# A change to a kernel

A Trainium2 kernel in Tile. Each change is traced through the code before it is run; then its result is given, and at the end why.

## The inputs

From the reference program:

~~~python
D_MODEL = 2048
BATCH = 1
SEQ = 256
DEPTH = 1
CHUNK = 64
Q_BLOCK = 128
PLE_DIM = 256
NORM_EPS = 1e-6
RW_HEADS = 16
RW_HEAD_DIM = 64
RW_WIDTH = RW_HEADS * RW_HEAD_DIM
RW_DECAY_LORA = 64
RW_A_LORA = 64
RW_GATE_LORA = 160
RW_GN_EPS = 64e-5
RW_COLS = 3 * RW_WIDTH + RW_DECAY_LORA + RW_A_LORA + RW_GATE_LORA
RW_SPLITS = (RW_WIDTH, 2 * RW_WIDTH, 3 * RW_WIDTH, 3 * RW_WIDTH + RW_DECAY_LORA, 3 * RW_WIDTH + RW_DECAY_LORA + RW_A_LORA)
MLA_HEADS = 8
MLA_Q_RANK = 512
MLA_KV_RANK = 512
MLA_NOPE = 128
MLA_ROPE = 64
MLA_V = 128
MLA_COLS = MLA_Q_RANK + MLA_KV_RANK + MLA_ROPE
ROPE_BASE = 10000.0
GATE_COLS = 2 * D_MODEL
IN_COLS = RW_COLS + MLA_COLS + GATE_COLS
D_FF = 5632
CONV_W = 3
kernel_name = 'hybrid_rwkv7_mla_convffn_block'
~~~

The reference program's inputs, by name, type and shape:

~~~text
x: float32 [1, 256, 2048]
p: float32 [1, 1, 256, 256]
positions: int32 [1, 256]
pre_mix_norm: float32 [1, 2048]
w_in: float32 [1, 2048, 8544]
rw_mu: float32 [1, 3360]
rw_w0: float32 [1, 1024]
rw_w2: float32 [1, 64, 1024]
rw_a0: float32 [1, 1024]
rw_a2: float32 [1, 64, 1024]
rw_g2: float32 [1, 160, 1024]
rw_k_k: float32 [1, 1024]
rw_k_a: float32 [1, 1024]
rw_r_k: float32 [1, 16, 64]
rw_lnx_w: float32 [1, 1024]
rw_lnx_b: float32 [1, 1024]
mla_q_norm: float32 [1, 512]
mla_w_q_up: float32 [1, 512, 1536]
mla_kv_norm: float32 [1, 512]
mla_w_kv_up: float32 [1, 512, 2048]
w_branch_rw: float32 [1, 1024, 2048]
w_branch_mla: float32 [1, 1024, 2048]
w_out: float32 [1, 2048, 2048]
post_mix_norm: float32 [1, 2048]
pre_ffn_norm: float32 [1, 2048]
w_up: float32 [1, 2048, 11264]
conv_w: float32 [1, 3, 11264]
conv_b: float32 [1, 11264]
w_down: float32 [1, 5632, 2048]
post_ffn_norm: float32 [1, 2048]
w_ple: float32 [1, 256, 2048]
w_ple_gate: float32 [1, 2048, 2048]
ple_norm: float32 [1, 2048]
~~~

## The kernel

This version passes the check below. Parts that the changes do not touch are left out, as marked.

~~~python
from contextlib import ExitStack, nullcontext
from itertools import chain
import numpy as np
import concourse.bass as bass
import concourse.tile as tile
from concourse import mybir
F32 = mybir.dt.float32
F32R = mybir.dt.float32r
I32 = mybir.dt.int32
AF = mybir.ActivationFunctionType
ALU = mybir.AluOpType
AX = mybir.AxisListType
PSUM = bass.MemoryType.PSUM
P = 128
T = 256
D = 2048
KB = D // P
C = 64
NCH = T // C
NPAIR = 8
NFF = 44
WC = 1024
NH = 8
DS = float(np.exp(-0.5))
STEP, CHUNK, SUB = 2.4, 2.8, 1.56
NONE, READY, FREE, HOLD, AHEAD, TAIL = 0, 2, 3, 5, 6, 7
INV_FREQ = [1.0, 0.7498942017555237, 0.5623413324356079, 0.4216965138912201, 0.3162277638912201, 0.23713737726211548,
            0.17782793939113617, 0.1333521455526352, 0.10000000149011612, 0.0749894231557846, 0.05623413249850273,
            0.04216964915394783, 0.03162277489900589, 0.023713737726211548, 0.017782794311642647, 0.013335213996469975,
            0.009999999776482582, 0.007498942315578461, 0.005623413249850273, 0.0042169648222625256,
            0.003162277629598975, 0.0023713738191872835, 0.0017782794311642647, 0.0013335214462131262,
            0.0010000000474974513, 0.0007498941849917173, 0.000562341301701963, 0.0004216965171508491,
            0.0003162277571391314, 0.00023713737027719617, 0.00017782794020604342, 0.0001333521504420787]
_VEC = [("g_pre", 16), ("g_ffn", 16), ("mu", 27), ("w0", 8), ("a0", 8), ("k_k", 8), ("k_a", 8), ("r_k", 8),
        ("lnx_w", 8), ("lnx_b", 8), ("q_norm", 4), ("kv_norm", 4), ("cw0", 88), ("cw1", 88), ("cw2", 88), ("cb", 88)]
VO, _n = {}, 0
for _k, _w in _VEC:
    VO[_k] = _n
    _n += _w
NV = _n
_CST = [("ident", 128), ("bones", 128), ("gmask", 128), ("lm", 32), ("m16", 4), ("m32", 2), ("i16", 16),
        ("smask", 256), ("hsel", 2)]
_CSM = [("ones", 2), ("amask", 384), ("freq", 1)]
# ... lines 44 to 51 left out
NM = _n
def _consts():
    c, mc = np.zeros((128, NC_), np.float32), np.zeros((128, NM), np.float32)
    def put(k, a):
        d, o = (c, CO) if k in CO else (mc, MO)
        d[:, o[k]:o[k] + a.shape[1]] = a
    i = np.arange(128)
# ... lines 59 to 75 left out
    put("freq", np.tile(np.array(INV_FREQ, np.float32), 4)[:, None])
    return c, mc
_TWO_PI = 2.0 * np.pi
def _bits(v, n):
    m, e = np.frexp(v)
    return float(np.ldexp(np.floor(m * 2 ** n), e - n))
# ... lines 82 to 85 left out
MAGIC = 12582912.0
PIMAX = 3.1415925
def hybrid_block(tc, A):
# ... lines 89 to 95 left out
    cp = es.enter_context(tc.tile_pool(name="cp", bufs=1))
    cst = cp.tile([P, NC_], F32, name="cst")
    vec = cp.tile([P, NV], F32, name="vec")
    def V(k, i=0, n=1):
        return vec[:, VO[k] + i:VO[k] + i + n]
    def K(k, i=0, n=128):
        return cst[:, CO[k] + i:CO[k] + i + n]
    st = cp.tile([P, 64], F32, name="st")
    sp = es.enter_context(tc.tile_pool(name="sp", bufs=4))
    wp = es.enter_context(tc.tile_pool(name="wp", bufs=2))
    nch = [0]
    def wchunk(ap, k, keep=None):
        nch[0] += 1
        h, l = [], []
        with tc.high_priority(None if nch[0] > 8 else 0):
            raw = wp.tile([P, WC], F32, name="raw", bufs=3)
            nc.sync.dma_start(raw[:], ap)
            for c in range(0, WC, 512):
                if keep is None:
                    hi = wp.tile([P, 512], F32R, name="hi", bufs=5)
                    lo = wp.tile([P, 512], F32R, name="lo", bufs=5)
                else:
                    hi, lo = keep(c // 512)
                nc.scalar.copy(hi[:], raw[:, c:c + 512])
# ... lines 120 to 122 left out
        def cols(s):
            def at(i, c, n):
                c += i * (WC // k)
                return s[c // 512][:, c % 512:c % 512 + n]
            return at
        return cols(h), cols(l)
    def split(hi, lo, src):
        act(hi, src, AF.Copy)
        tt(out=lo, in0=src, in1=hi.bitcast(F32), op=ALU.subtract)
    def fm(ps, parts, cols, first, last):
        for x, (hi, lo, mov) in enumerate(parts):
            for i in range(len(mov)):
                for c, col in enumerate(cols):
                    mm(ps[:, c, :], hi(i, col, P), mov[i][2], start=first and x == 0 and i == 0, stop=False)
        for x, (hi, lo, mov) in enumerate(parts):
            for i in range(len(mov)):
                for c, col in enumerate(cols):
                    mm(ps[:, c, 0:T], lo(i, col, P), mov[i][0], start=False,
                       stop=last and x == len(parts) - 1 and i == len(mov) - 1)
    def fm3(ps, hi, lo, cols, mov, first, last):
        n, m = len(mov), len(cols)
        for i in range(n):
            for c, col in enumerate(cols):
                f, l = first and c == 0 and i == 0, last and c == m - 1 and i == n - 1
                mm(ps[:, c, :], hi(i, col, P), mov[i][:, 0:T], start=f, stop=False)
                mm(ps[:, c, :], hi(i, col, P), mov[i][:, T:2 * T], start=False, stop=False)
                mm(ps[:, c, :], lo(i, col, P), mov[i][:, 0:T], start=False, stop=l)
            yield 1
    def tm(ps, hi, lo, sta, first, last, tok=(0, 1)):
        n = len(sta)
        for i in range(n):
            f, l = first and i == 0, last and i == n - 1
            for t in tok:
                h, x = sta[i][:, t * P:t * P + P], sta[i][:, T + t * P:T + t * P + P]
                for g, b in enumerate(ps[t]):
                    mm(b[:], h, hi(i, g * 512, 512), start=f, stop=False)
                for g, b in enumerate(ps[t]):
                    mm(b[:], h, lo(i, g * 512, 512), start=False, stop=False)
                for g, b in enumerate(ps[t]):
                    mm(b[:], x, hi(i, g * 512, 512), start=False, stop=l)
    RA, RB = 1.681914091, 0.703952253
    def rsqrt(dst, v, w):
        t, p = w
        ts(out=dst.bitcast(I32), in0=v.bitcast(I32), scalar1=-0.5, scalar2=float(0x5F1FFFF9), op0=ALU.mult, op1=ALU.add)
        if dst.shape[1] == 1:
            ts(out=t, in0=dst, scalar1=dst, scalar2=v, op0=ALU.mult, op1=ALU.mult)
        else:
            tt(out=t, in0=dst, in1=dst, op=ALU.mult)
            tt(out=t, in0=t, in1=v, op=ALU.mult)
        stt(out=dst, in0=t, scalar=-RA / RB, in1=dst, op0=ALU.add, op1=ALU.mult)
        if dst.shape[1] == 1:
            ts(out=t, in0=dst, scalar1=dst, scalar2=v, op0=ALU.mult, op1=ALU.mult)
        else:
            tt(out=t, in0=dst, in1=dst, op=ALU.mult)
            tt(out=t, in0=t, in1=v, op=ALU.mult)
        ts(out=p, in0=t, scalar1=-0.375 * RB ** 5, scalar2=1.25 * RB ** 3, op0=ALU.mult, op1=ALU.add)
        tt(out=p, in0=p, in1=t, op=ALU.mult)
        stt(out=dst, in0=p, scalar=-1.875 * RB, in1=dst, op0=ALU.add, op1=ALU.mult)
    def rstd_col(dst, ss, n):
        v = sp.tile([P, 6], F32, name="rv")
        w = dst.shape[1]
        ts(out=v[:, 0:w], in0=ss, scalar1=1.0 / n, scalar2=1e-6, op0=ALU.mult, op1=ALU.add)
        rsqrt(dst, v[:, 0:w], (v[:, 2:2 + w], v[:, 4:4 + w]))
    def to_fm(ptile, dst, rows, gain, kbs):
        for k in range(kbs[0], kbs[1], 2):
            ps = ptile("tr")
            for kb in (k, k + 1):
                o = ps[:, (kb - k) * T:(kb - k) * T + T]
                for t in range(2):
                    nc.tensor.transpose(o[:, t * P:t * P + P], rows[:, t, kb * P:kb * P + P], ident)
                if gain is not None:
                    g = V(gain, kb)
                    a = act(dst[kb][0], o, AF.Copy, scale=g)
                    v = stt(out=dst[kb][1], in0=o, scalar=g, in1=dst[kb][0].bitcast(F32),
                            op0=ALU.mult, op1=ALU.subtract)
            if gain is None:
                o = ps[:].rearrange("p (k t) -> p k t", k=2)
                hi, lo = (two(dst[k][x], dst[k + 1][x]) for x in range(2))
# ... lines 201 to 205 left out
    big = es.enter_context(tc.tile_pool(name="big", bufs=1))
    def act_tile(nm, o=0):
        t = big.tile([P, KB * 2 * T + 128], F32R, name=nm, tag="act")
        return [(t[:, x:x + T], t[:, x + T:x + 2 * T], t[:, x:x + 2 * T]) for x in range(o, o + KB * 2 * T, 2 * T)]
    def two(a, b):
        return bass.AP(a.tensor, a.offset, [a.ap[0], [b.offset - a.offset, 2], a.ap[1]])
    def row_tile(nm, s, shape=None, dt=F32):
        return big.tile(shape or [P, 2, D], dt, name=nm, tag=f"row{s}")
    def y_tile(nm):
        return row_tile(nm, 1, [P, 16 * T + 128], F32R)[:, 8:8 + 16 * T].rearrange("p (b t) -> p b t", b=8)
    uT = act_tile("uT", 8)
    psd = esp.enter_context(tc.tile_pool(name="psd", bufs=4, space=PSUM))
    pss = esp.enter_context(tc.tile_pool(name="pss", bufs=2, space=PSUM))
    nsm = [0]
    def small(nm, par=None):
        if par is None:
            par = nsm[0] % 2
            nsm[0] += 1
        return pss.tile([P, 512], F32, name=nm, tag=f"s{par}")
    xT = row_tile("xT", 0, [P, KB, T])
    def x_load(eng, kb, n):
        eng.dma_start(xT[:, kb:kb + n, :], A["xT"][kb // 4].rearrange("p (k t) -> p k t", k=4)[:, kb % 4:kb % 4 + n, :])
    def x_split(kb):
        g = V("g_pre", kb)
        act(uT[kb][0], xT[:, kb, :], AF.Copy, scale=g)
        stt(out=uT[kb][1], in0=xT[:, kb, :], scalar=g, in1=uT[kb][0].bitcast(F32),
            op0=ALU.mult, op1=ALU.subtract)
    def x_part(q):
        x_load(nc.sync, 4 * q, 4)
        for kb in range(4 * q, 4 * q + 4):
            x_split(kb)
    xn = row_tile("xn", 1)
    xr = A["x"].rearrange("(t p) d -> p t d", p=P)
    def stat_part(i):
        t, c = i // 2, slice(i % 2 * 1024, i % 2 * 1024 + 1024)
        x = xn[:, t, c]
        nc.sync.dma_start(x, xr[:, t, c])
        act(x, x, AF.Square, accum_out=st[:, i:i + 1])
    umov = [b[2] for b in uT]
    es_z = ExitStack()
    zp = es_z.enter_context(tc.tile_pool(name="zp", bufs=2, side="right"))
    es_e = ExitStack()
    mp = es_e.enter_context(tc.tile_pool(name="mp", bufs=1))
    mp.tile([P, 8], F32, name="off")
    def e1(nm, shape=None, dt=F32):
        return mp.tile(shape or [P, T], dt, name=nm, tag="e1", bufs=5)
    def e2(nm, shape=None, dt=F32):
        return mp.tile(shape or [P, 2 * T], dt, name=nm, tag="e2", bufs=17)
    def dense(mov, chunks, kc, ahead=None, cols=(0, P)):
        ps = psd.tile([P, 2, T], F32, name="d")
        n = len(chunks)
        for q, ap in enumerate(chunks):
            if ahead is not None:
                ahead(q)
            hi, lo = early.pop() if early else wchunk(ap, kc)
            yield from fm3(ps, hi, lo, cols, mov[kc * q:kc * q + kc], q == 0, q == n - 1)
        return ps
    def win_duo(i, ahead=None):
        return dense(umov, [A["w_in"][i, q] for q in range(4)], 4, ahead)
    def run(g):
        while True:
            try:
                next(g)
            except StopIteration as e:
                return e.value
    def weave(chains, work, units):
        due = 0.0
        while chains:
            chains = [g for g in chains if next(g, None) is not None]
            due += units
            while due >= 1.0:
                due -= 1.0
                next(work, None)
    def evac(out, ps, **k):
        with tc.high_priority():
            act(out, ps, AF.Copy, **k)
    def rw_mix(ps, i, dst, nb=2):
        with tc.high_priority():
            for c in range(nb):
                act(dst[:, c, :], ps[:, c, :], AF.Copy, scale=omu[:, i + c:i + c + 1])
                stt(out=dst[:, c, 1:T], in0=ps[:, c, 0:T - 1], scalar=V("mu", i + c), in1=dst[:, c, 1:T],
                    op0=ALU.mult, op1=ALU.add)
    def scaled(out, ps, nb=2):
        evac(out, ps)
        tt(out=out, in0=out, in1=rsb[:].unsqueeze(1).to_broadcast([P, nb, T]), op=ALU.mult)
    def bcast(col, dst):
        rb = e1("rb", [P, 2, P])
        for t in range(2):
            act(rb[:, t, :], col[:, t:t + 1].to_broadcast([P, P]), AF.Copy)
        rs = small("rs")
        for t in range(2):
            nc.tensor.transpose(rs[:, t * P:t * P + P], rb[:, t, :], ident)
        if dst is None:
            return rs[:, 0:T]
        act(dst, rs[:, 0:T], AF.Copy)
    def latent(duos):
        z = [e2("lat", [P, 2, T]) for h in range(2)]
        pq = small("ssq")
        for h in range(2):
# ... lines 305 to 307 left out
            for t in range(2):
                for c in range(2):
                    f = h == 0 and t == 0 and c == 0
                    mm(pq[:, 2 * t:2 * t + 2], sq[:, c, t * P:t * P + P], KM("ones", 2), start=f,
                       stop=h == 1 and t == 1 and c == 1)
        return z, pq
    def latent_norm(z, pq, gain):
        s2 = sp.tile([P, 2], F32, name="s2")
        ss = sp.tile([P, 2], F32, name="ss")
# ... lines 317 to 332 left out
    for _ in range(9):
        mm(pw[:, 0:P], warm[:, 0:P], warm[:, 0:P], start=True, stop=True)
    raw = wp.tile([P, WC], F32, name="raw", bufs=3)
# ... lines 336 to 345 left out
    for c in range(2):
        x_split(c)
        hi = wp.tile([P, 512], F32R, name="hi", bufs=5)
        lo = wp.tile([P, 512], F32R, name="lo", bufs=5)
# ... lines 350 to 355 left out
    cm = mp.tile([P, NM], F32, name="cm")
    def KM(k, n=128, i=0):
        return cm[:, MO[k] + i:MO[k] + i + n]
    def first(q):
        if q:
            x_part(q)
    pos_i = e1("pos_i", dt=I32)
    def second(q):
        if q == 0:
            nc.sync.dma_start(cst[:, 0:P], A["cst"][:, 0:P])
        elif q == 1:
            nc.sync.dma_start(pos_i[:], A["positions"].partition_broadcast(P))
        elif q == 3:
            stat_part(0)
    def third(q):
        if q == 0:
            nc.sync.dma_start(cm[:], A["cm"])
        elif q % 2:
            stat_part(1 + q // 2)
    def fourth(q):
        if q == 0:
            nc.sync.dma_start(vec[:, KB:], A["vec"][:, KB:])
        elif q == 1:
            stat_part(3)
        elif q == 2:
            nc.sync.dma_start(cst[:, P:NC_], A["cst"][:, P:NC_])
    def by_turns(gens, n):
        out = {}
        while len(out) < len(gens):
            for g in gens:
                for _ in range(n):
                    if g not in out:
                        try:
                            next(g)
                        except StopIteration as e:
                            out[g] = e.value
        return [out[g] for g in gens]
# ... lines 393 to 396 left out
    cosT = mp.tile([P, T], F32, name="cosT")
    sinT = mp.tile([P, T], F32, name="sinT")
# ... lines 399 to 401 left out
    def reduce_by(dst, src, period, shift):
        nt = e1("nt")
        ts(out=nt[:], in0=src, scalar1=1.0 / (_TWO_PI * period), scalar2=shift, op0=ALU.mult, op1=ALU.add)
        ts(out=nt[:], in0=nt[:], scalar1=MAGIC, scalar2=None, op0=ALU.add)
        ts(out=nt[:], in0=nt[:], scalar1=MAGIC, scalar2=None, op0=ALU.subtract)
        for i, c in enumerate((PI1, PI2, PI3, PI4)):
            stt(out=dst, in0=nt[:], scalar=-c * period, in1=src if i == 0 else dst, op0=ALU.mult, op1=ALU.add)
    reduce_by(ang[:], ang[:], 16384.0, 0.0)
    red = e1("red")
# ... lines 411 to 418 left out
    hw0 = cp.tile([P, 8], F32, name="hw0")
    ha0 = cp.tile([P, 8], F32, name="ha0")
    oka = cp.tile([P, 8], F32, name="oka")
# ... lines 422 to 424 left out
    omu = cp.tile([P, 27], F32, name="omu")
# ... lines 426 to 431 left out
    LM = zp.tile([P, 7, T], F32R, name="LM", bufs=1)
    akv = latent(lat[2:4])
    ps = run(dense(umov, [A["w_in1"][q] for q in range(2)], 8, cols=(0,)))
    rsb = mp.tile([P, T], F32, name="rsb")
# ... lines 436 to 448 left out
    zz = [[zp.tile([P, 2, T], F32, name="z0")], [], [], []]
# ... lines 450 to 464 left out
    Q = [slice(32 * i, 32 * i + 32) for i in range(4)]
    for i in (0, 2):
        ts(out=sinT[Q[i]], in0=sinT[Q[i]], scalar1=-1.0, scalar2=None, op0=ALU.mult)
    kpe = [mp.tile([P, T], F32, name=f"kpe{i}") for i in range(2)]
# ... lines 469 to 478 left out
    def up2(ap, lat):
        ps = yield from dense(lat, [ap], 4)
        o = e2("upo", [P, 2, T])
        evac(o[:], ps[:])
        return o
    def u_part(q):
        for kb in range(4 * q, 4 * q + 4):
            stt(out=xT[:, kb, :], in0=xT[:, kb, :], scalar=V("g_pre", kb), in1=rsb[:], op0=ALU.mult, op1=ALU.mult)
        for kb in range(4 * q, 4 * q + 4, 2):
            split(*(two(uT[kb][x], uT[kb + 1][x]) for x in range(2)), xT[:, kb:kb + 2, :])
    qp = []
    for j in range(2):
# ... lines 491 to 495 left out
        a = mp.tile([P, 2, T], F32, name=f"qp{j}")
# ... lines 497 to 501 left out
    for g in range(2):
        pv = [[psd.tile([P, 512], F32, name=f"dv{t}", tag="d")] for t in range(2)]
# ... lines 504 to 510 left out
    SC = float(192.0 ** -0.5)
    mix = row_tile("mix", 0, [P, KB, T])
    ymla = y_tile("ymla")
    def attention(h, q, k):
        pr = []
        for qi in range(2):
            n = P * (qi + 1)
            ps = small("sc")
            mm(ps[:, 0:n], q[:, qi * P:qi * P + P], k[:, 0:n], start=True, stop=False)
            mm(ps[:, 0:n], qp[h // 2][:, qi * P:qi * P + P], kpe[h % 2][:, 0:n], start=False, stop=True)
            yield 1
            s = e1("s")
            stt(out=s[:, 0:n], in0=ps[:, 0:n], scalar=SC, in1=KM("amask", n, P * qi), op0=ALU.mult, op1=ALU.add)
            m = mp.tile([P, 4], F32, name="m", bufs=4)
# ... lines 525 to 542 left out
        v1 = vt[2 + h // 4][:, (h % 4) * P:(h % 4) * P + P]
        mm(po[:, 0:T], v0, pT[:, 0:T], start=True, stop=False)
        mm(po[:, P:T], v1, pT[:, T:T + P], start=False, stop=True)
        split(ymla[:, h, 0:T], ymla[:, h, T:2 * T], po[:, 0:T])
    def rw_in(q, zz, blocks=range(3)):
        for b in blocks:
            ps = yield from win_duo(5 + 3 * q + b)
            z = zp.tile([P, 2, T], F32, name=f"z{b}")
            rw_mix(ps, 3 + 8 * b + 2 * q, z[:])
            zz.append(z)
    rw0 = chain(rw_in(0, zz[0], (1, 2)), rw_in(1, zz[1], (0,)))
    qk = []
    def qk_up(g):
        q = yield from up2(A["w_q"][g], cq)
        k = yield from up2(A["w_kv"][g], ckv)
        qk.append((q, k))
    run(qk_up(0))
    for g in range(4):
        def work(g=g):
            if g < 3:
                yield from qk_up(g + 1)
            for _ in range(12):
                next(rw0, None)
                yield 1
# ... lines 567 to 571 left out
    def branch_mla(j):
        pb = yield from dense(ym, [A["w_bm"][j, q] for q in range(2)], 4)
        evac(mix[:, 2 * j:2 * j + 2, :], pb[:], scale=0.5)
# ... lines 575 to 577 left out
    ep = es_e.enter_context(tc.tile_pool(name="ep", bufs=1))
    Xbs, krs = [[ep.tile([P, NCH, 2, C], F32, name=f"{nm}{i}") for i in range(2)] for nm in ("Xb", "kb")]
    for n in Xbs + krs:
        nc.gpsimd.memset(n[:], 0.0)
    rp16 = ep.tile([P, 16, 2 * NCH * 16], F32, name="rp16")
    nc.gpsimd.memset(rp16[:, 15, :], 1.0)
    def bc(ap, n):
        return ap.unsqueeze(1).to_broadcast([P, n, P])
    def rw_pair(J, j, k, r, v):
        par = j % 2
        def e1(nm, shape=None, dt=F32):
            return ep.tile(shape or [P, T], dt, name=nm, tag=f"e1{par}", bufs=7)
        def e2(nm, shape=None, dt=F32):
            return ep.tile(shape or [P, 2 * T], dt, name=nm, tag=f"e2{par}", bufs=3)
        def small(nm):
            return pss.tile([P, 512], F32, name=nm, tag=f"s{par}")
        c4 = lambda ap: ap.rearrange("p (c n) -> p c n", c=NCH)
        heads = ((0, slice(0, 64)), (1, slice(64, 128)))
        lwr = ep.tile([P, 4, P], F32, name="lwr", tag="lwr", bufs=2)
        nc.scalar.dma_start(lwr[:], A["w_lora"][j].rearrange("p (a n) -> p a n", a=4))
        yield NONE, STEP
        lws = ep.tile([P, 2, P], F32R, name="lws", tag="lws", bufs=2)
# ... lines 600 to 605 left out
        for x, o in enumerate((pw, pa)):
            mm(o, lws[:, x, :], LM[:, x, :], start=x == 0, stop=False)
            mm(o, lws[:, x, :], LM[:, 2 + 4 * x, :], start=False, stop=x == 1)
        yield NONE, STEP
        cs = e1("cs")
# ... lines 611 to 619 left out
        pp = ep.tile([P, NCH, C + 1], F32, name=f"pp{par}", bufs=2)
# ... lines 621 to 625 left out
        kk = e1("kk")
        act(kk[:], k, AF.Copy, scale=V("k_k", j))
        yield NONE, STEP
        sq = e1("sq1")
        act(sq[:], kk[:], AF.Square)
        yield NONE, STEP
        pq = small("pq")
        for t in range(2):
            mm(pq[:, 2 * t:2 * t + 2], sq[:, t * P:t * P + P], K("hsel", 0, 2), start=t == 0, stop=t == 1)
        yield NONE, STEP
        if par == 0:
            J["nv"] = sp.tile([P, 4, 2, 4], F32, name="nv")
        nv = J["nv"]
        ts(out=nv[:, 0, par, :], in0=pq[:, 0:4], scalar1=1e-24, scalar2=None, op0=ALU.max)
        if par == 1:
            nvs = [nv[:, i].rearrange("p r n -> p (r n)") for i in range(4)]
            rsqrt(nvs[1], nvs[0], nvs[2:])
        yield NONE, STEP
        rb = e1("rb", [P, 4, C])
        act(rb[:], nv[:, 1, par, :].unsqueeze(2).to_broadcast([P, 4, C]), AF.Copy)
        yield NONE, STEP
        nr = small("nr")
        for t in range(2):
# ... lines 649 to 651 left out
        yield NONE, STEP
        yield HOLD, STEP
        bk = ep.tile([P, NCH, 3 * C], F32, name=f"bk{par}", bufs=1)
        kr = ep.tile([P, NCH, P], F32, name=f"kr{par}", bufs=1)
# ... lines 656 to 670 left out
        for _ in range(3):
# ... lines 672 to 675 left out
        tt(out=bo[:], in0=v, in1=pr[:, 0:T], op=ALU.mult)
        yield READY, STEP
        gm = ep.tile([P, NCH, 2, 2, C], F32, name=f"gm{par}", bufs=1)
        n = ep.tile([P, NCH, C], F32, name=f"n{par}", bufs=1)
# ... lines 680 to 702 left out
        if par == 0:
            J["dg"] = ep.tile([P, 2, NCH, 16], F32, name="dg", tag="dg", bufs=1)
            J["xc"] = ep.tile([P, 2, NCH, 16], F32, name="xc", bufs=1)
        dg, xc = J["dg"], J["xc"]
# ... lines 707 to 716 left out
                for i in range(o, o + 3):
                    nc.vector.stream_shuffle(out=rp16[:, i, :], in_=dg[:].rearrange("p r c j -> p (r c j)"),
                                             mask=[i] * 16 + [16 + i] * 16)
            yield NONE, SUB
        for t in range(1, 16):
            if par == 1:
                pd = ep.tile([P, 2 * NCH, 16], F32, name="pd", tag="dg", bufs=1)
                r8 = rp16[:].rearrange("p i (q j) -> p q i j", j=16)
                tt(out=pd[:, :, 0:t + 1], in0=x8[:, :, 0:t + 1], in1=r8[:, :, 0:t + 1, t], op=ALU.mult)
                nc.vector.tensor_reduce(out=x8[:, :, t], in_=pd[:, :, 0:t + 1], axis=AX.X, op=ALU.add)
            yield NONE, SUB
        lgs = ep.tile([P, 3, P], F32R, name="lgs", bufs=2)
        act(lgs[:, 0:2, :], lwr[:, 2:4, :], AF.Copy)
        tt(out=lgs[:, 2, :], in0=lwr[:, 2, :], in1=lgs[:, 0, :].bitcast(F32), op=ALU.subtract)
        tt(out=lgs[32:64, 1, :], in0=lwr[32:64, 3, :], in1=lgs[32:64, 1, :].bitcast(F32), op=ALU.subtract)
        xc = xc[:, par]
        Xc = ep.tile([P, NCH, 32], F32, name=f"Xc{par}", bufs=1)
        tt(out=Xc[:].rearrange("p c (b j) -> p c b j", j=16), in0=xc.unsqueeze(2).to_broadcast([P, NCH, 2, 16]),
           in1=K("m32", 0, 2).unsqueeze(1).unsqueeze(3).to_broadcast([P, NCH, 2, 16]), op=ALU.mult)
        yield NONE, STEP
        cc = lambda p: p[:, 0:T].rearrange("p (c n) -> p c n", c=NCH)
        Q = [slice(32 * i, 32 * i + 32) for i in range(4)]
        def each(nm, tiles, lhsT, rhs):
            ps = small(nm)
            for c in range(NCH):
                for i, o in tiles:
                    mm(ps[Q[o], 32 * c:32 * c + 32], lhsT(i, c), rhs[Q[i], c, :], start=True, stop=True)
            return ps[:, 0:P].rearrange("p (c n) -> p c n", c=NCH)
        YH = e1("YH")
        Y, H = [YH[:, P * i:P * i + P].rearrange("p (c n) -> p c n", c=NCH) for i in range(2)]
        own = [(i, i) for i in range(4)]
        nc.vector.transpose(out=Y, in_=Xc[:])
        yield AHEAD, STEP
        ph = each("ph", own, lambda i, c: n[Q[i], c, i % 2 * 32:i % 2 * 32 + 32], Y)
        with tc.high_priority():
# ... lines 752 to 770 left out
        for h in range(2):
# ... lines 772 to 775 left out
            o = pb[:, 0:T].rearrange("p (c n) -> p c n", c=NCH)
            act(bt[:, :, h, :], o, AF.Copy) if h == 0 else nc.vector.tensor_copy(bt[:, :, h, :], o)
        yield FREE, STEP
        sv = e2("sv", [P, NCH, 2, C])
        av = e2("av", [P, NCH, 2, C])
        pv = small("pv")
        two = lambda ap: ap.rearrange("p h n -> p (h n)")
        for c in range(NCH):
            nc.tensor.transpose(pv[:, c * P:c * P + P], two(vw[:, c]), ident)
        with tc.high_priority():
            act(sv[:].rearrange("p c h n -> p (c h n)"), pv[:], AF.Copy)
        nc.gpsimd.tensor_copy(av[:], sv[:])
        R = ep.tile([P, C], F32, name=f"R{par}", bufs=1)
        lo_, hi_ = slice(0, 64), slice(64, 128)
        yield NONE, STEP
        for c in range(NCH):
            yield NONE, CHUNK
            pc = small("pc")
            b = lambda i: pc[:, i * P:i * P + P]
            o = lambda i, h, hs: pc[hs, i * P + h * C:i * P + h * C + C]
            mm(b(0), two(gm[:, c, 0]), two(sv[:, c]), start=True, stop=True)
            act(R[lo_, :], o(0, 0, lo_), AF.Copy)
            act(R[hi_, :], o(0, 1, hi_), AF.Copy)
            yield NONE, CHUNK
            mm(pc[:, P:P + C], two(Xb[:, c]), R[:], start=True, stop=True)
            act(av[lo_, c, 0, :], o(1, 0, lo_), AF.Copy, scale=-1.0)
            act(av[hi_, c, 1, :], o(1, 0, hi_), AF.Copy, scale=-1.0)
            if c < NCH - 1:
                pC = pp[:, c, C:C + 1]
                s0 = ep.tile([P, 2, C], F32, name=f"s0{par}", bufs=1)
                act(two(s0[:]), two(sv[:, c]), AF.Copy, scale=pC)
            yield NONE, CHUNK
            if c < NCH - 1:
                mm(b(2), two(bt[:, c]), two(av[:, c]), start=True, stop=True)
                for h, hs in heads:
                    stt(out=sv[hs, c + 1, h, :], in0=o(2, h, hs), scalar=pC[hs], in1=s0[hs, h, :],
                        op0=ALU.mult, op1=ALU.add)
        y = e1("y", [P, NCH, C])
        py = small("yc")
        for c in range(NCH):
            for lt, rt in ((kb[:, c], sv), (gm[:, c, 1], av))[c == 0:]:
                for h, hs in heads:
                    mm(py[hs, c * C:c * C + C], lt[:, h, :], rt[:, c, h, :], start=rt is sv or c == 0, stop=rt is av)
        act(y[:], cc(py), AF.Copy)
        yield TAIL, STEP
        if par == 0:
            J["gs"] = sp.tile([P, 5, 2, NCH], F32, name="gs")
        gs = J["gs"][:, :, par]
        bc4 = lambda ap: ap.unsqueeze(2).to_broadcast([P, NCH, C])
        nc.vector.tensor_reduce(out=gs[:, 0, :], in_=y[:], axis=AX.X, op=ALU.add)
        ts(out=gs[:, 0, :], in0=gs[:, 0, :], scalar1=1.0 / C, scalar2=None, op0=ALU.mult)
        tt(out=y[:], in0=y[:], in1=bc4(gs[:, 0, :]), op=ALU.subtract)
        yield NONE, STEP
        sq = e1("sq1", [P, NCH, C])
        act(sq[:], y[:], AF.Square)
        nc.vector.tensor_reduce(out=gs[:, 1, :], in_=sq[:], axis=AX.X, op=ALU.add)
        ts(out=gs[:, 1, :], in0=gs[:, 1, :], scalar1=1.0 / C, scalar2=64e-5, op0=ALU.mult, op1=ALU.add)
        yield NONE, STEP
        if par == 1:
            g8 = [J["gs"][:, i].rearrange("p r n -> p (r n)") for i in range(5)]
            rsqrt(g8[2], g8[1], g8[3:])
        for _ in range(3):
            yield NONE, STEP
        tt(out=y[:], in0=y[:], in1=bc4(gs[:, 2, :]), op=ALU.mult)
        yield NONE, STEP
        yield NONE, STEP
        pm = small("pm")
        for c in range(NCH):
            for hs in (lo_, hi_):
                mm(pm[hs, c * C:c * C + C], y[hs, c, :], ident[hs, hs], start=c == 0, stop=c == NCH - 1)
        y = e1("yf")
        act(y[:], pm[:, 0:T], AF.Identity, scale=V("lnx_w", j), bias=V("lnx_b", j))
        yield NONE, STEP
        tt(out=y[:], in0=y[:], in1=bo[:], op=ALU.add)
        yield NONE, STEP
        pg = small("pgt")
        mm(pg[:, 0:T], lgs[:, 0, :], LM[:, 3, :], start=True, stop=False)
        mm(pg[:, 0:T], lgs[:, 0, :], LM[:, 4, :], start=False, stop=False)
        mm(pg[:, 0:T], lgs[:, 2, :], LM[:, 3, :], start=False, stop=False)
        mm(pg[:, 0:T], lgs[0:96, 1, :], LM[0:96, 5, :], start=False, stop=True)
        tt(out=y[:], in0=y[:], in1=pg[:, 0:T], op=ALU.mult)
        split(yrw[:, j, 0:T], yrw[:, j, T:2 * T], y[:])
    def gate(i, tag="zt"):
        g = zp.tile([P, 2, T], F32, name="g", tag=tag)
        ps = yield from win_duo(i)
        with tc.high_priority():
            act(g[:], ps[:], AF.Tanh, scale=0.5)
        return g
    def gate_mla(j):
        g = yield from gate(25 + j)
        m = mix[:, 2 * j:2 * j + 2, :]
        stt(out=m, in0=g[:], scalar=1.0, in1=m, op0=ALU.add, op1=ALU.mult)
    grw = []
    TAGS = ["z0", "z1", "z2"] * 2 + ["zt"] * 2
# ... lines 870 to 882 left out
            g = yield from gate(17 + j, TAGS[j])
            act(g[:], g[:], AF.Copy, scale=0.5, bias=0.5)
            grw.append(g)
    work = dense_work()
    def duo(q):
        while len(zz[q]) < 3:
            next(work)
        J = {}
        return [rw_pair(J, 2 * q + c, *[z[:, c, :] for z in zz[q]]) for c in range(2)]
    due = 0.0
    cur, nxt, old, mark, free, q = duo(0), [], [], 0, False, 0
    while cur or old:
        if old:
            m = [next(g, None) for g in old][0]
            if m is None:
                old = []
        if cur:
            m = [next(g, None) for g in cur][0]
            if m[0] == AHEAD and q < 3:
                q += 1
                nxt, mark = duo(q), 0
            free = free or m[0] == FREE
            if m[0] == TAIL:
                assert not old
                old, cur = cur, []
        if nxt and mark != READY and (mark != HOLD or free):
            mark = [next(g, None) for g in nxt][0][0]
        if nxt and mark == READY and not cur:
            cur, nxt, free = nxt, [], False
        due += m[1] if m else STEP
        while due >= 1.0:
            due -= 1.0
            next(work, None)
    run(work)
    es_e.close()
    es_t = ExitStack()
    pe = es_t.enter_context(tc.tile_pool(name="pe", bufs=1))
    e = pe.tile([P, 2, D], F32, name="e")
    pS = pe.tile([P, 2, 2 * T], F32R, name="pS")
    pf = e[:, 0, 0:2 * T].rearrange("p (k t) -> p k t", k=2)
# ... lines 923 to 925 left out
    gtp = es_m.enter_context(tc.tile_pool(name="gtp", bufs=2))
    mixs = es_m.enter_context(tc.tile_pool(name="mxp", bufs=1)).tile([P, KB, 2 * T], F32R, name="mixs")
    yr = [yrw[:, b, :] for b in range(8)]
    for j in range(8):
# ... lines 930 to 932 left out
        t3 = gtp.tile([P, 2, T], F32, name="g3")
        with tc.high_priority():
            tt(out=t3[:], in0=g[:], in1=pb[:], op=ALU.mult)
        (tt if j >= 6 else nc.gpsimd.tensor_tensor)(out=t3[:], in0=t3[:], in1=mix[:, d, :], op=ALU.add)
        def mixed(t3=t3, d=d):
            split(mixs[:, d, 0:T], mixs[:, d, T:2 * T], t3[:])
# ... lines 939 to 943 left out
    def queued(ins):
        return nullcontext() if ins is None else tc.issue_after(ins.ins)
    def tm_all(pool, w, stat, done, late=0, keep=None, side=(), after=None):
        side = list(side)
        n = w.shape[0] // 2
        q = 0
        for gs, kc in (((0, 1), 1), ((2,), 2), ((3,), 2)):
            ps = [[pool.tile([P, 512], F32, name=f"e{t}" if g == 2 else f"o{t}{g % 3}") for g in gs] for t in range(2)]
            held = []
            for k in range(0, n, kc):
                own = gs == (3,) and k >= n - late
                if side:
                    side.pop(0)()
                with queued(after[q] if after and q < 2 else None):
                    hi, lo = wchunk(w[q], kc, (lambda c, k=k: keep(k - n + late + c)) if own and keep else None)
                q += 1
                a = (ps, hi, lo, [stat(k + c) for c in range(kc)], k == 0, k + kc == n)
                tm(*a, (0,) if own else (0, 1))
                if own:
                    held.append(a)
            for t in range(2):
                if t == 1:
                    for a in held:
                        tm(*a, (1,))
                for g, b in zip(gs, ps[t]):
                    done(t, g, b)
    def load(dst, src):
        return lambda: nc.sync.dma_start(dst, src)
    def gain_bc(pool, ap, name="gbc"):
        g = pool.tile([P, D], F32, name=name)
        return g, [load(g[:, c:c + 1024], ap[c:c + 1024].partition_broadcast(P)) for c in range(0, D, 1024)]
    def col4(c0):
        return st[:, c0:c0 + 8].rearrange("p (t g) -> p t g", t=2)
    def post(gb, mg, gbc, c0):
        late = []
        def done(t, g, b):
            junk = gb.tile([P, 512], F32, name="junk", bufs=2)
            cs_ = slice(g * 512, g * 512 + 512)
            with tc.high_priority():
                act(junk[:], b[:], AF.Square, accum_out=col4(c0)[:, t, g:g + 1])
                def gained():
                    tt(out=mg[:, t, cs_], in0=b[:], in1=gbc[:, cs_], op=ALU.mult)
                if g < 3:
                    gained()
                else:
                    late.append(gained)
                if len(late) == 2:
# ... lines 991 to 994 left out
    def rstd4(r, c0):
        nc.vector.tensor_reduce(out=r, in_=col4(c0), axis=AX.X, op=ALU.add)
        rstd_col(r, r, D)
    def post_rows(h, mg, c0, dst, gain):
        r = st[:, c0 + 8:c0 + 10]
        for g in range(4):
            cs_ = slice(g * 512, g * 512 + 512)
            for t in range(2):
                i = stt(out=h[:, t, cs_], in0=mg[:, t, cs_], scalar=r[:, t:t + 1], in1=h[:, t, cs_], op0=ALU.mult, op1=ALU.add)
                if g == 0:
                    rows = i
            a, v = to_fm(lambda nm: trp.tile([P, 512], F32, name=nm), dst, h, gain, (4 * g, 4 * g + 4))
            if g == 0:
                order = [rows, v]
        return order + [a]
    trp = es_t.enter_context(tc.tile_pool(name="trp", bufs=2, space=PSUM))
    def embed(pool, gs):
        for g in gs:
            hi, lo = wchunk(A["w_ple"][g], 2)
            ps = [[pool.tile([P, 512], F32, name=f"e{t}")] for t in range(2)]
            tm(ps, hi, lo, [pS[:, 0, :], pS[:, 1, :]], True, True)
            for t in range(2):
                act(e[:, t, g * 512:g * 512 + 512], ps[t][0][:], AF.Copy, scale=0.5)
# ... lines 1018 to 1022 left out
    with tc.tile_pool(name="gb", bufs=1) as gb, tc.tile_pool(name="pso", bufs=1, space=PSUM, reuse_waits="tile") as pso:
        gbc, gl = gain_bc(gb, A["g_pm"])
        for t in range(2):
            pso.tile([P, 512], F32, name=f"e{t}")
# ... lines 1027 to 1031 left out
    fp = es_f.enter_context(tc.tile_pool(name="fp", bufs=1))
    f = fp.tile([P, NFF, T], F32, name="f")
    es_g = ExitStack()
    es_g.enter_context(tc.tile_pool(name="pad", bufs=1, side="right")).tile([P, 72], F32, name="pad")
    fsp = es_g.enter_context(tc.tile_pool(name="fs", bufs=4, side="right"))
    gb = es_g.enter_context(tc.tile_pool(name="gb2", bufs=1, side="right"))
    with tc.tile_pool(name="fw", bufs=2) as fw, tc.tile_pool(name="psu", bufs=3, space=PSUM, reuse_waits="tile") as psu:
        u2m = u2
        zc = [fp.tile([P, 2, T + 2], F32, name=f"zc{i}") for i in range(2)]
        for z in zc:
            nc.gpsimd.memset(z[:, :, 0:2], 0.0)
        def conv_sum(j, ps):
            z = zc[j % 2]
            y = fw.tile([P, 2, T], F32, name="cy")
            with tc.high_priority():
                act(y[:], ps[:, :, 0:T], AF.Copy)
                tt(out=z[:, :, 2:T + 2], in0=ps[:, :, T:2 * T], in1=y[:], op=ALU.add)
        def conv(j):
            z = zc[j % 2]
            y = fw.tile([P, 2, T], F32, name="cy")
            tt(out=z[:, :, 2:T + 2], in0=z[:, :, 2:T + 2], in1=u2s[:].unsqueeze(1).to_broadcast([P, 2, T]), op=ALU.mult)
            for c in range(2):
                m = j + NFF * c
                act(y[:, c, :], z[:, c, 2:T + 2], AF.Identity, bias=V("cb", m), scale=V("cw2", m))
                stt(out=y[:, c, :], in0=z[:, c, 1:T + 1], scalar=V("cw1", m), in1=y[:, c, :], op0=ALU.mult, op1=ALU.add)
                stt(out=y[:, c, :], in0=z[:, c, 0:T], scalar=V("cw0", m), in1=y[:, c, :], op0=ALU.mult, op1=ALU.add)
            act(y[:, 0, :], y[:, 0, :], AF.Gelu_apprx_tanh)
            tt(out=f[:, j, :], in0=y[:, 0, :], in1=y[:, 1, :], op=ALU.mult)
        highs = row_tile("highs", 1, [P, 16 * T + 128], F32R)[:, 8:8 + 16 * T].rearrange("p (b n) -> p b n", b=8)
        pu, parts = {}, []
        for n, (j, q) in enumerate([(j, q) for q in range(4) for j in range(3)] + [(j, q) for j in range(3, NFF) for q in range(4)]):
            if q == 0:
                pu[j] = psu.tile([P, 2, 512], F32, name="d")
            ps = pu[j]
            with queued(rows[n] if n < 2 else None):
                keep = None if j < 3 else lambda c: (highs[:, 2 * q + c, :],
                                                     wp.tile([P, 512], F32R, name=("hi", "lo")[c], bufs=5))
                parts.append((*wchunk(A["w_up"][j, q], 4, keep), u2m[4 * q:4 * q + 4]))
            if j < 3 or q == 3:
                fm(ps, parts, [0, P], j > 2 or q == 0, q == 3)
                parts = []
            if j < 2 and q == 3:
                conv_sum(j, ps)
            if (j, q) == (0, 3):
                with queued(rows[2]):
                    for t in range(2):
                        for g in range(4):
                            junk = gb.tile([P, 512], F32, name="junk", bufs=2)
# ... lines 1080 to 1082 left out
            if (j, q) == (3, 0):
                rbr = fp.tile([P, 2, P], F32, name="rbr")
                for t in range(2):
                    act(rbr[:, t, :], r[:, t:t + 1].to_broadcast([P, P]), AF.Copy)
                prb = trp.tile([P, 512], F32, name="tr")
                for t in range(2):
                    nc.tensor.transpose(prb[:, t * P:t * P + P], rbr[:, t, :], ident)
                u2s = fp.tile([P, T], F32, name="u2s")
# ... lines 1091 to 1094 left out
                conv(2)
            if j > 2 and q == 3:
                conv_sum(j, ps)
                conv(j)
    mg = row_tile("mg2", 1)
    h2 = act_tile("h2T")
    with tc.tile_pool(name="psw", bufs=1, space=PSUM, reuse_waits="tile") as psw:
        gbc, gl = gain_bc(gb, A["g_pf"])
        gple, gl2 = gain_bc(gb, A["g_pl"], "gple")
        def f_split(kb):
            s = fsp.tile([P, 2 * T], F32R, name="fsplit")
            split(s[:, 0:T], s[:, T:2 * T], f[:, kb, :])
            return s
# ... lines 1108 to 1111 left out
        def gated(t, g, b):
            cs_ = slice(g * 512, g * 512 + 512)
            x = e[:, t, cs_]
            end = g == 3 and t == 1
            if g == 3 and t == 0:
                tt(out=eg[:], in0=e[:, 1, cs_], in1=gple[:, cs_], op=ALU.mult)
            th = gb.tile([P, 512], F32, name="th", tag="junk", bufs=2)
            junk = gb.tile([P, 512], F32, name="junk", bufs=2)
            with tc.high_priority():
# ... lines 1121 to 1123 left out
                if end:
                    stt(out=eg[:], in0=th[:], scalar=1.0, in1=eg[:], op0=ALU.add, op1=ALU.mult)
                else:
                    tt(out=x, in0=x, in1=gple[:, cs_], op=ALU.mult)
                if g == 3:
                    finish(t)
        def finish(t):
            r = st[:, 46 + t:47 + t]
            nc.vector.tensor_reduce(out=r, in_=col4(38)[:, t, :], axis=AX.X, op=ALU.add)
            rstd_col(r, r, D)
            for a in range(0, D, 512):
                q = nc.scalar if a % 1024 else nc.sync
                n = 512
                o, x = h[:, t, a:a + n], eg[:] if t == 1 and a == D - n else e[:, t, a:a + n]
                stt(out=o, in0=x, scalar=r, in1=o, op0=ALU.mult, op1=ALU.add)
                q.dma_start(orow[:, t, a:a + n], o)
        es_f.close()
        es_f = ExitStack()
        lp = es_f.enter_context(tc.tile_pool(name="late", bufs=1, reuse_waits="tile"))
        late = lp.tile([P, 10, 2, 512], F32R, name="late")
        eg = lp.tile([P, 512], F32, name="eg")
# ... lines 1145 to 1150 left out
def _layout(I):
    A = {}
# ... lines 1153 to 1155 left out
    A["pT"] = np.ascontiguousarray(f("p")[0].T)
    A["positions"] = np.ascontiguousarray(np.asarray(I["positions"])[0].astype(np.int32, copy=False))
    A["cst"], A["cm"] = _consts()
    i = np.arange(P)
    vec = np.zeros((P, NV), np.float32)
    def cols(k, a):
        a = np.asarray(a).reshape(-1, P).T
        vec[:, VO[k]:VO[k] + a.shape[1]] = a
# ... lines 1164 to 1176 left out
    def stat(w, blocks, kc):
        kb = w.shape[0] // P
        out = np.empty((len(blocks), kb // kc, P, kc, 2, P), np.float32)
        wr = w.reshape(kb // kc, kc, P, w.shape[1])
        for i, b in enumerate(blocks):
            for c in range(2):
                out[i, :, :, :, c, :] = wr[:, :, :, b[c]:b[c] + P].transpose(0, 2, 1, 3)
        return out.reshape(len(blocks), kb // kc, P, kc * 2 * P)
# ... lines 1185 to 1198 left out
    for j in range(8):
        c = slice(j * P, j * P + P)
        wl[j, :, 0], wl[j, :, 1] = np.tile(w2[:, c], (2, 1)), np.tile(a2[:, c], (2, 1))
        wl[j, :, 2], wl[j, 0:96, 3] = g2[0:128, c], np.tile(g2[128:160, c], (3, 1))
# ... lines 1203 to 1214 left out
    def mov(w):
        r = w.reshape(-1, P, D)
        q = w.reshape(-1, 2, P, D)
        return np.concatenate([r[:, :, 0:1024]] + [q[:, :, :, c:c + 512].transpose(0, 2, 1, 3).reshape(-1, P, 1024)
                                                  for c in (1024, 1536)], 0)
# ... lines 1220 to 1224 left out
def kernel(**inputs):
    import concourse.bacc as bacc
    from concourse.bass_utils import run_bass_kernel_spmd
    arrays = _layout(inputs)
    nc = bacc.Bacc("TRN2", target_bir_lowering=False, num_devices=1)
    A = {k: nc.dram_tensor(f"in_{k}", a.shape, mybir.dt.from_np(a.dtype), kind="ExternalInput").ap()
         for k, a in arrays.items()}
    A["out"] = nc.dram_tensor("out_0", (T, D), F32, kind="ExternalOutput").ap()
    with tile.TileContext(nc) as tc:
        hybrid_block(tc, A)
    r = run_bass_kernel_spmd(nc, [{f"in_{k}": a for k, a in arrays.items()}], core_ids=[0])
    return r.results[0]["out_0"].reshape(1, T, D)
~~~

## The check

Each version is built for the chip and then run in the instruction-level simulator with its race detector on. The run must end, and the outputs must be finite and agree with the reference within bounds. A version can fail by a data race, a semaphore race, a deadlock, NaN or inf, wrong values, a read of memory that it has not written, or a refusal by the build. The simulator fills memory that was never written with NaN and refuses most reads of bytes that still belong to an earlier tile. Tile gives a tile its slot at its first write; tiles of one tag take their slots in the order in which the code first writes them, while other ready work may be reordered; a deadlock over slots is found when the kernel is built.

## Change 1, to the kernel above

~~~diff
--- before.py
+++ after.py
@@ -23,7 +23,7 @@
 NH = 8
 DS = float(np.exp(-0.5))
 STEP, CHUNK, SUB = 2.4, 2.8, 1.56
-NONE, READY, FREE, HOLD, AHEAD, TAIL = 0, 2, 3, 5, 6, 7
+NONE, READY, FREE, HOLD, AHEAD, TAIL, CHUNKS, REST = 0, 2, 3, 5, 6, 7, 8, 9
 INV_FREQ = [1.0, 0.7498942017555237, 0.5623413324356079, 0.4216965138912201, 0.3162277638912201, 0.23713737726211548,
             0.17782793939113617, 0.1333521455526352, 0.10000000149011612, 0.0749894231557846, 0.05623413249850273,
             0.04216964915394783, 0.03162277489900589, 0.023713737726211548, 0.017782794311642647, 0.013335213996469975,
@@ -634,7 +634,7 @@
             mm(pq[:, 2 * t:2 * t + 2], sq[:, t * P:t * P + P], K("hsel", 0, 2), start=t == 0, stop=t == 1)
         yield NONE, STEP
         if par == 0:
-            J["nv"] = sp.tile([P, 4, 2, 4], F32, name="nv")
+            J["nv"] = sp.tile([P, 4, 2, 4], F32, name="nv", bufs=2)
         nv = J["nv"]
         ts(out=nv[:, 0, par, :], in0=pq[:, 0:4], scalar1=1e-24, scalar2=None, op0=ALU.max)
         if par == 1:
@@ -725,7 +725,7 @@
                 tt(out=pd[:, :, 0:t + 1], in0=x8[:, :, 0:t + 1], in1=r8[:, :, 0:t + 1, t], op=ALU.mult)
                 nc.vector.tensor_reduce(out=x8[:, :, t], in_=pd[:, :, 0:t + 1], axis=AX.X, op=ALU.add)
             yield NONE, SUB
-        lgs = ep.tile([P, 3, P], F32R, name="lgs", bufs=2)
+        lgs = ep.tile([P, 3, P], F32R, name="lgs", bufs=4)
         act(lgs[:, 0:2, :], lwr[:, 2:4, :], AF.Copy)
         tt(out=lgs[:, 2, :], in0=lwr[:, 2, :], in1=lgs[:, 0, :].bitcast(F32), op=ALU.subtract)
         tt(out=lgs[32:64, 1, :], in0=lwr[32:64, 3, :], in1=lgs[32:64, 1, :].bitcast(F32), op=ALU.subtract)
@@ -789,7 +789,7 @@
         lo_, hi_ = slice(0, 64), slice(64, 128)
         yield NONE, STEP
         for c in range(NCH):
-            yield NONE, CHUNK
+            yield (NONE if c else CHUNKS), CHUNK
             pc = small("pc")
             b = lambda i: pc[:, i * P:i * P + P]
             o = lambda i, h, hs: pc[hs, i * P + h * C:i * P + h * C + C]
@@ -819,7 +819,7 @@
         act(y[:], cc(py), AF.Copy)
         yield TAIL, STEP
         if par == 0:
-            J["gs"] = sp.tile([P, 5, 2, NCH], F32, name="gs")
+            J["gs"] = sp.tile([P, 5, 2, NCH], F32, name="gs", bufs=2)
         gs = J["gs"][:, :, par]
         bc4 = lambda ap: ap.unsqueeze(2).to_broadcast([P, NCH, C])
         nc.vector.tensor_reduce(out=gs[:, 0, :], in_=y[:], axis=AX.X, op=ALU.add)
@@ -834,8 +834,9 @@
         if par == 1:
             g8 = [J["gs"][:, i].rearrange("p r n -> p (r n)") for i in range(5)]
             rsqrt(g8[2], g8[1], g8[3:])
-        for _ in range(3):
-            yield NONE, STEP
+        yield NONE, STEP
+        yield NONE, STEP
+        yield REST, STEP
         tt(out=y[:], in0=y[:], in1=bc4(gs[:, 2, :]), op=ALU.mult)
         yield NONE, STEP
         yield NONE, STEP
@@ -891,13 +892,16 @@
         return [rw_pair(J, 2 * q + c, *[z[:, c, :] for z in zz[q]]) for c in range(2)]
     due = 0.0
     cur, nxt, old, mark, free, q = duo(0), [], [], 0, False, 0
+    rest = chunks = False
     while cur or old:
-        if old:
+        if old and not (rest and cur and not chunks):
             m = [next(g, None) for g in old][0]
+            rest = m is not None and m[0] == REST
             if m is None:
                 old = []
         if cur:
             m = [next(g, None) for g in cur][0]
+            chunks = chunks or m[0] == AHEAD
             if m[0] == AHEAD and q < 3:
                 q += 1
                 nxt, mark = duo(q), 0
@@ -908,7 +912,7 @@
         if nxt and mark != READY and (mark != HOLD or free):
             mark = [next(g, None) for g in nxt][0][0]
         if nxt and mark == READY and not cur:
-            cur, nxt, free = nxt, [], False
+            cur, nxt, free, chunks = nxt, [], False, False
         due += m[1] if m else STEP
         while due >= 1.0:
             due -= 1.0
~~~

### Trace

1. The hunks in order:
   - Two marks are added, CHUNKS=8 and REST=9.
   - `nv` in pool `sp` goes from the pool default of 4 buffers to 2.
   - `lgs` in `ep` goes from 2 to 4.
   - The first chunk yield becomes CHUNKS.
   - `gs` in `sp` goes from 4 to 2.
   - The third of the three idle yields in the tail becomes REST.
   - The driver gains `rest` and `chunks`. An `old` that has yielded REST is not advanced while `cur` exists and `chunks` is false.
   - `chunks` turns true when `cur` yields AHEAD, and is cleared when `nxt` becomes `cur`.
   - No shape, engine or operand changes.

2. Are the marks unambiguous? `mark` is compared only with READY and HOLD, and `nxt` stops at READY, before CHUNKS or REST can come from it. The CHUNKS value of 8 is matched by no line: `chunks = chunks or m[0] == AHEAD` tests 6. The variable's name does not match its test, but the effect is only an earlier resumption, at AHEAD instead of the chunk loop.

3. First trip by hand. `cur = duo(0)` and `old` is empty. At AHEAD, `chunks` becomes True, q becomes 1, `nxt = duo(1)`, and `nxt` takes one step in the same iteration. At TAIL `old` becomes pair 0, and `rest` is False. If `nxt` is at READY, `cur` becomes pair 1 and `chunks` False. `old` then takes five calls:
   - The `gs` mean and subtraction.
   - The square and variance.
   - The `rsqrt`, up to the first idle yield.
   - The second idle yield.
   - REST.

   From the sixth iteration it is skipped until pair 1 reaches AHEAD. Between READY and AHEAD pair 1 makes at least the fifteen `t` yields, so the pause is real.

4. Can `m` be undefined or stale while `old` is skipped? The skip requires `cur` to be non-empty, so `m = [next(g, None) for g in cur][0]` runs in that iteration. `due += m[1]` then uses `cur`'s step, as it did before, since `cur` always overwrote `old`'s value. The pacing of `work` is unchanged.

5. Does the pause let `assert not old` fire? `old` resumes in the iteration after AHEAD. It needs about six calls:
   - The multiply.
   - An idle step.
   - `pm` with `yf`.
   - The `bo` add.
   - The `pgt` step, which ends the generator and gives None.

   That is five productive calls. From AHEAD, `cur` still has at least FREE, one NONE, and 4 × 3 = 12 chunk yields before TAIL. `old` is empty well before that. The assertion holds on trips 1, 2 and 3.

6. The end of the loop. For q = 3, AHEAD creates no `nxt` but still sets `chunks`, because that line precedes the `q < 3` test. After its TAIL `cur` is empty, so `not (rest and cur and ...)` is true and `old` drains. When `cur` is empty and `nxt` is not yet READY, `old` advances as before, so `nxt` has the same number of iterations to become READY. `rest` is cleared when `m` is None, so it does not leak into the next `old`. No pair is lost.

7. `lgs`: who holds slots? One default tag `lgs` serves both parities. Pair 0's two tiles are read at `mm(pg[:, 0:T], lgs[:, 0, :], ...)`, which now comes after pair 1 writes its own two before AHEAD. With 2 slots, pair 1's write would wait for reads emitted later; the 4 slots hold both. Pair 2's `lgs` is written only after pair 2 is `cur`, which follows pair 1's TAIL, when pair 0 is finished. So four are live at most.

8. `nv` at 2: one tile per duo, last read by `act(rb[:], nv[:, 1, par, :]...)` before HOLD. The previous duo's tile is dead by then. Two suffice. `gs` at 2: allocated after TAIL, last read by `bc4(gs[:, 2, :])`, now after the pause. The next `gs` comes after the next TAIL, when `old` has ended by step 5. One is live, two exist.

9. PSUM tags `s0` and `s1`, 2 slots each. At REST `old` holds none: `py` was read by `act(y[:], cc(py), AF.Copy)` before TAIL. After resumption three streams share a tag. Can two open tiles starve `pm`? Suppose `cur` holds one tile across a yield and `nxt` holds `pq`. `pq`'s reader is `ts(out=nv[:, 0, par, :], in0=pq[:, 0:4], ...)`, which needs no further slot of the tag. `pm` and `pgt` are each written and read inside one step. The printed readers do not depend on a later tile of the same tag, so no cycle within this tag is printed. The readers at lines 752–770 are left out.

10. `e1` tags, 7 slots per parity. Paused, `old` holds `y` and, if it comes from this tag (its allocation is left out), `bo`. `cur` adds its own `bo` and `YH`. What happens at `yf`? In the AHEAD iteration `nxt` only loads `lwr`. In the next iterations it casts `lws` and does the two-part matmul, around the same time as `old`'s `pm`, so few `cs`-group tiles are open when `yf` is taken. `yf`'s readers need `pgt` of another tag, and `y` is freed by `pm`. No printed cycle arises. Lines 611–625 and 680–702 are left out, so the full count is not formed.

11. Other live data across the pause: does `cur` overwrite anything the tail still reads? The tail reads `y`, `bo`, `gs`, `lgs`, `LM`, `ident` and `vec`. `gm`, `n`, `R`, `sv`, `av`, `kb` and `Xb` are last read before TAIL. `lwr` is last read by the `lgs` lines before AHEAD, and the next duo's load is emitted at AHEAD, so its two slots suffice. `yrw[:, j, ...]` rows are disjoint by `j`. Their printed readers come after `run(work)`; the body of `dense_work` is partly left out.

12. Engine legality: nothing was added to any queue; the instructions only move in emission order. Tile derives semaphores from accesses, so the moved `tt(out=y[:], ...)` still waits on `rsqrt`, and `pm` still waits on `y`. The PSUM flags of `pm` and `pgt` stay within their own tiles, each a bank. The Trainium skill's PSUM page says `first_mm` clears bits over the bank and the quadrants written, and no other group shares those banks while these are open.

13. Space: `lgs` adds 2 × 3 × 128 × 4 = 3072 bytes. `nv` gives back 2 × 128 and `gs` 2 × 160, 576 in all. Net growth is 2496 bytes per partition. The total cannot be formed, because many tile lines are left out. This is a residual build risk.

14. Weighing. No data race, stale read or lost pair follows from the printed lines. The riskiest new access is the late read of `lgs` in `pgt` after the next pair has written its own, and `bufs=4` closes it. The remaining doubts are space and hidden `e1` counts. The forecast is a pass.

Verdict before the run: it passes the check (chance of passing: 85 in 100).

### Result

The version passed the check.

## Why change 1 passed

A near version deadlocked:

~~~text
DeadlockException: Deadlock detected!
Tile lgs_4983 (needed by I-4984, InstActivation from kernel.py::729) is waiting for a slot of tag 'lgs' (without tag= or offset=, a tile's tag is its name) of pool 'ep' (bufs=2); all of that tag's slots are held by lgs_3553, lgs_3559.
Tile lwr_5027 (needed by I-5028, InstDMACopy from kernel.py::597) is waiting for a slot of tag 'lwr' (without tag= or offset=, a tile's tag is its name) of pool 'ep' (bufs=2); all of that tag's slots are held by lwr_3581, lwr_3583.
Tile h_9524 (needed by I-9720, InstDMACopy from kernel.py::975) is waiting for a slot of tag 'row0' of pool 'big' (bufs=1); all of that tag's slots are held by mix_1509.
[cut]
~~~

From that version to this one:

~~~diff
--- before.py
+++ after.py
@@ -635,5 +635,5 @@
         yield NONE, STEP
         if par == 0:
-            J["nv"] = sp.tile([P, 4, 2, 4], F32, name="nv")
+            J["nv"] = sp.tile([P, 4, 2, 4], F32, name="nv", bufs=2)
         nv = J["nv"]
         ts(out=nv[:, 0, par, :], in0=pq[:, 0:4], scalar1=1e-24, scalar2=None, op0=ALU.max)
@@ -726,5 +726,5 @@
                 nc.vector.tensor_reduce(out=x8[:, :, t], in_=pd[:, :, 0:t + 1], axis=AX.X, op=ALU.add)
             yield NONE, SUB
-        lgs = ep.tile([P, 3, P], F32R, name="lgs", bufs=2)
+        lgs = ep.tile([P, 3, P], F32R, name="lgs", bufs=4)
         act(lgs[:, 0:2, :], lwr[:, 2:4, :], AF.Copy)
         tt(out=lgs[:, 2, :], in0=lwr[:, 2, :], in1=lgs[:, 0, :].bitcast(F32), op=ALU.subtract)
@@ -790,5 +790,5 @@
         yield NONE, STEP
         for c in range(NCH):
-            yield NONE, CHUNK
+            yield (NONE if c else CHUNKS), CHUNK
             pc = small("pc")
             b = lambda i: pc[:, i * P:i * P + P]
@@ -820,5 +820,5 @@
         yield TAIL, STEP
         if par == 0:
-            J["gs"] = sp.tile([P, 5, 2, NCH], F32, name="gs")
+            J["gs"] = sp.tile([P, 5, 2, NCH], F32, name="gs", bufs=2)
         gs = J["gs"][:, :, par]
         bc4 = lambda ap: ap.unsqueeze(2).to_broadcast([P, NCH, C])
~~~

The easiest break is the pause on `old`. After REST the tail stands still until the next pair yields AHEAD, but that pair writes its own `lgs` before AHEAD, and the paused tail still has to read its two tiles in `mm(pg[:, 0:T], lgs[:, 0, :], ...)`. Two parities in two duos make four live tiles, and `bufs=4` holds them. The following duo writes `lgs` only after the next TAIL, when `assert not old` has held.

The near version already paused but kept `bufs=2`. Its message shows the result: `lgs_4983` waits while `lgs_3553` and `lgs_3559` hold every slot, and `lwr_5027` waits on `lwr_3581` and `lwr_3583`, whose last printed reads are the lines that write `lgs`. The cycle likely closes through the next duo's LoRA PSUM tile: it needs the stuck `lwr`, and tiles of one tag are first written in code order, so the tail's later `pm` or `pgt` queues behind it. The allocation of that tile is left out. The `row0` wait is likely downstream.

Before the change two slots served because `old` moved every iteration and ended before `cur` reached `lgs`. The deciding rule is slot holding and first-write order, from the code and the message.

On a chip. No chip run of this version is shown, and a pass in the simulator leaves that open.

The trace in hindsight. The forecast was right. Step 7 decided it: it found the late `pgt` reads, counted four live `lgs` tiles, and said that with 2 slots the next write would wait for reads emitted later, as the near run showed.

Step 5 is false in "It needs about six calls" and "five productive calls": after REST `old` needs five calls, one of them an idle yield, so four do work. Its conclusion stands.

The pass settles the build doubts of steps 10 and 13, the `e1` count and space. Steps 9 and 10 rested partly on left-out lines, and step 11 on the partly left-out `dense_work`.

To carry over. When a change pauses one generator until another reaches a mark, count the tiles of each tag that the paused one still has to read and those that the other holds at one time before that mark; if `bufs` does not cover both, the other's write waits for reads emitted later, which can deadlock.
